# A change to a kernel

A Trainium2 kernel in Tile. Each change is traced through the code before it is run; then its result is given, and at the end why.

## The inputs

From the reference program:

~~~python
D_MODEL = 2048
BATCH = 1
SEQ = 256
DEPTH = 1
HEAD_DIM = 128
ATTN_GROUPS = ((128, 1), (512, 4), (2048, 16))
N_GROUPS = 3
ATTN_HEADS_PER_GROUP = 8
ATTN_QKV_WIDTH = N_GROUPS * ATTN_HEADS_PER_GROUP * HEAD_DIM
ATTN_OUT_WIDTH = ATTN_HEADS_PER_GROUP * HEAD_DIM
HGRN_HEADS = 8
HGRN_KEY_DIM = 128
HGRN_VAL_DIM = 128
HGRN_WIDTH = HGRN_HEADS * HGRN_KEY_DIM
HGRN_CHUNK = 64
ROPE_THETA = 10000.0
NORM_EPS = 1e-6
D_FF = -(-8 * D_MODEL // (3 * 256)) * 256
IN_COLS = 3 * ATTN_QKV_WIDTH + 4 * HGRN_WIDTH + 2 * D_MODEL
kernel_name = "hybrid_dilated_attn_hgrn2_gated_block"
_drawn_inputs = setup_inputs
def setup_inputs(seed: int = 0) -> dict:
    key = jax.random.key(seed)
    ks = jax.random.split(key, 16)
    f32 = jnp.float32
    def w(k, shape, fan_in):
        return jax.random.normal(k, shape, f32) * (fan_in ** -0.5)
    def gain(k, shape):
        return 1.0 + 0.02 * jax.random.normal(k, shape, f32)
    return {
        "x": jax.random.normal(ks[0], (BATCH, SEQ, D_MODEL), f32),
        "w_in": w(ks[1], (DEPTH, D_MODEL, IN_COLS), D_MODEL),
        "w_attn_branch": w(ks[2], (DEPTH, ATTN_OUT_WIDTH, D_MODEL), ATTN_OUT_WIDTH),
        "w_hgrn_branch": w(ks[3], (DEPTH, HGRN_HEADS * HGRN_VAL_DIM, D_MODEL), HGRN_HEADS * HGRN_VAL_DIM),
        "w_mix_out": w(ks[4], (DEPTH, D_MODEL, D_MODEL), D_MODEL),
        "hgrn_lower_bounds": 0.1 * jax.random.normal(ks[5], (DEPTH + 1, HGRN_WIDTH), f32),
        "hgrn_norm_gain": gain(ks[6], (DEPTH, HGRN_HEADS * HGRN_VAL_DIM)),
        "norm_mix_pre": gain(ks[7], (DEPTH, D_MODEL)),
        "norm_mix_post": gain(ks[8], (DEPTH, D_MODEL)),
        "w_ffn_gate_up": w(ks[9], (DEPTH, D_MODEL, 2 * D_FF), D_MODEL),
        "w_ffn_down": w(ks[10], (DEPTH, D_FF, D_MODEL), D_FF),
        "norm_ffn_pre": gain(ks[11], (DEPTH, D_MODEL)),
        "norm_ffn_post": gain(ks[12], (DEPTH, D_MODEL)),
    }
def setup_inputs(seed=0):
    import zlib
    import numpy as np
    out = dict(_drawn_inputs(seed))
    spreads = {}
    factors = {'hgrn_lower_bounds': 5.505,
     'hgrn_norm_gain': 3.56,
     'norm_mix_post': 3.467,
     'norm_ffn_pre': 3.494,
     'norm_ffn_post': 5.042}
    for name, (base, spread) in spreads.items():
        noise = np.random.default_rng([zlib.crc32(name.encode()), seed]).standard_normal(out[name].shape)
        drawn = base * np.exp(spread * noise) if base else spread * noise
        out[name] = __import__('jax').numpy.asarray(drawn.astype(out[name].dtype))
    for name, factor in factors.items():
        out[name] = (out[name] * factor).astype(out[name].dtype)
    return out
~~~

## The kernel

This version passes the check below. Parts that the changes do not touch are left out, as marked.

~~~python
from collections import deque
from contextlib import ExitStack
import numpy as np
import concourse.bacc as bacc
import concourse.bass as bass
import concourse.tile as tile
from concourse import mybir
from concourse._compat import with_exitstack
from concourse.bass_utils import run_bass_kernel_spmd
from concourse.masks import make_identity
F32 = mybir.dt.float32
F32R = mybir.dt.float32r
I32 = mybir.dt.int32
AF = mybir.ActivationFunctionType
OP = mybir.AluOpType
P = 128
S = 256
# ... lines 18 to 22 left out
HW = 1024
EPS = 1e-6
QSCALE = HD ** -0.5
LEVELS = (1, 2, 4, 8, 16, 32)
COL_Q, COL_K, COL_V = 0, 3072, 6144
COL_QR, COL_FR, COL_IR, COL_GR = 9216, 10240, 11264, 12288
COL_GA, COL_GB = 13312, 15360
# ... lines 30 to 33 left out
    k = steps.count("7")
    return [(steps[:i].count(x) + k * (x == "8"), int(x == "7")) for i, x in enumerate(steps)]
EARLY = [order(x) for x in ["88878878", "87878787"] + ["87877877"] * 6 + ["88787787", "88787878"]]
FFN = [order(x) for x in ["88878787"] + ["87877877", "87877877", "87877877", "87877877", "87877877", "87877877", "87877877", "87877877", "87877877"]]
DOWN = [[((n + 16 * j) % 22, n in by7) for n in range(KF // 2)] for j, by7 in enumerate( ([4, 6, 8, 10, 12, 14, 16, 18], [0, 2, 4, 6, 8, 10, 12, 14, 16, 18]))]
TURN = 1
# ... lines 40 to 46 stand in the diff
READY, PACE, READY_IN, READY_TWICE = {(2, 1), (2, 3), (3, 1), (3, 3), (4, 1), (4, 3), (5, 1), (5, 3), (6, 1), (6, 3), (7, 1), (7, 3), (8, 1), (8, 3), (9, 1), (9, 3), (10, 1), (10, 3), (11, 6), (11, 10), (11, 14), (12, 4), (12, 8), (12, 12), (12, 16)}, (4, 6), ((-5, 0), (2, 110)), ((2, 64),)
class Block:
    def __init__(self, kind, w, nk, col, xs, evac, pre=None, mid=None, post=None):
        self.kind, self.w, self.nk, self.col = kind, w, nk, col
        self.xs, self.evac = xs, evac
        self.pre, self.mid, self.post = pre, mid, post
# ... lines 53 to 55 left out
        self.banks, self.at, self.side = None, {}, None
class Wide:
    def __init__(self, w, cols, order, xs, seven, evac, prep=None, pre=None, post=None, turn=None):
        self.w, self.cols, self.order, self.xs, self.seven = w, cols, order, xs, seven
# ... lines 60 to 62 left out
        self.bank, self.open, self.rest, self.flip, self.at = {}, set(), None, False, {}
        self.whole = True
class Step:
    def __init__(self, block, i, unit, half):
        self.block, self.i, self.unit, self.half = block, i, unit, half
        self.raw = self.parts = None
        self.home = self.rest = self.between = self.ready = self.sums = None
        self.last = i == block.steps - 1
@with_exitstack
def tile_hybrid_block(ctx: ExitStack, tc: tile.TileContext, t, out):
# ... lines 73 to 75 left out
    stream = ctx.enter_context(tc.tile_pool(name="stream", bufs=1, reuse_waits="tile"))
    rpool = ctx.enter_context(tc.tile_pool(name="rpool", bufs=1, reuse_waits="tile"))
    hpool = ctx.enter_context(tc.tile_pool(name="hpool", bufs=1, reuse_waits="tile"))
    dram = ctx.enter_context(tc.tile_pool(name="dram", bufs=1, space=bass.MemoryType.DRAM))
# ... lines 80 to 86 left out
    def hslot(s):
        return hpool.tile([P, 2, 512], F32, tag="h", bufs=4, name=nm(s))
    psum = {n: ctx.enter_context(ExitStack()) for n in ("acc", "aux")}
# ... lines 90 to 103 left out
    def aux():
        return bank_of("aux")
    def acc_bank():
        return bank_of("acc")
    def p3(s, dtype, n, bufs, tag=None):
        return pool["now"].tile([P, n], dtype, tag=tag or s, bufs=bufs, name=nm(s))
    def four_e():
        return p3("e", F32, 2048, 1).rearrange("p (n c) -> p n c", n=4)
    def small(s, n=8, bufs=6):
        return cpool.tile([P, n], F32, tag=f"small{n}", bufs=bufs, name=nm(s))
    def mm(ps, lhsT, rhs, start, stop):
        nc.tensor.matmul(ps, lhsT, rhs, start=start, stop=stop, skip_group_check=True)
    def rsqrt_mean(dst, ss, n, bias=None):
        w = ss.shape[-1]
        v, y, a = (small(s)[:, :w] for s in ("v", "y", "a"))
        bias = bias or (eps[:, 0:1], eps[:, 1:2])
        nc.scalar.activation(y, ss, AF.Ln, scale=1.0 / n, bias=bias[0])
        nc.scalar.activation(y, y, AF.Exp, scale=-0.5)
        nc.vector.tensor_scalar(v, ss, -0.5 / n, bias[1], op0=OP.mult, op1=OP.add)
        if w == 1:
            nc.vector.scalar_tensor_tensor(out=a, in0=y, scalar=v, in1=y, op0=OP.mult, op1=OP.mult)
# ... lines 125 to 127 left out
        nc.vector.scalar_tensor_tensor(
            out=dst, in0=a, scalar=1.5, in1=y, op0=OP.add, op1=OP.mult
# ... lines 130 to 132 left out
    def enter(name):
        if name == "late":
            stage.pop_all().close()
        elif pool:
            pool["stack"].close()
        pool["stack"] = stage.enter_context(ExitStack())
        pool["now"] = pool["stack"].enter_context(
            tc.tile_pool(name=name, bufs=1, reuse_waits="tile")
        )
# ... lines 142 to 148 stand in the diff
    make_identity(nc, ident)
    nc.gpsimd.tensor_scalar(ones, ident, 0.0, 1.0, op0=OP.mult, op1=OP.add)
    eps = cpool.tile([P, 2], F32, name="eps")
    nc.gpsimd.memset(eps[:, 0:1], EPS)
    nc.gpsimd.memset(eps[:, 1:2], -0.5 * EPS)
    rowg = pool["now"].tile([48, P], F32, name="rowg")
# ... lines 155 to 157 left out
    r1c = cpool.tile([P, 2], F32, name="r1c")
    rzc = cpool.tile([P, 2], F32, name="rzc")
    r2c = cpool.tile([P, 2], F32, name="r2c")
    r3c = cpool.tile([P, 2], F32, name="r3c")
    def fslot(s):
        return pool["now"].tile([P, 1024], F32, tag="f", bufs=N_F, name=nm(s))
# ... lines 164 to 178 stand in the diff
        b.unit0 = len(units)
        blocks.append(b)
        for c in range(b.steps):
            if c % 2 == 0:
                units.append([])
            seq.append(Step(b, c, len(units) - 1, c % 2))
            units[-1].append(seq[-1])
    def add_seven(*args, flip, whole=True, stage=None, **kw):
# ... lines 187 to 189 left out
        blocks.append(b)
        for i in range(b.steps):
            seq.append(Step(b, i, len(units), 0))
            units.append([seq[-1]])
    def add_wide(w, nk, col, xs, ev):
        for i in range(2):
            add("W", w, nk, col + 256 * i, xs, both_halves(ev, i))
    def both_halves(ev, i):
        def go(banks):
            s = ptile("sum").rearrange("p (h t) -> p h t", h=2)
            for n, ps in enumerate(banks):
                nc.scalar.activation(s[:, n, :], ps[:, S:], AF.Copy)
            for n, ps in enumerate(banks):
                nc.vector.tensor_add(s[:, n, :], ps[:, :S], s[:, n, :])
            yield from ev(i, s)
        return go
    def parts(st):
        return (slice(0, 512), slice(512, 1024)) if st is seq[0] else (slice(0, 1024),)
    def load(u, half):
        if u >= len(units) or half >= len(units[u]):
            return
        st = units[u][half]
        b, i = st.block, st.i
# ... lines 213 to 216 left out
        if type(b) is Wide:
            m, by7 = b.order[i]
            for g, col in enumerate(b.cols):
                src = b.w[2 * m * P : (2 * m + 2) * P, col : col + 512]
                nc.sync.dma_start(
                    raw[:, g * 1024 : (g + 1) * 1024].rearrange("p (k c) -> p k c", k=2),
                    src.rearrange("(k p) c -> p k c", p=P),
                )
                if g == 0 and by7:
                    rows = b.w[(2 * m + 1) * P : (2 * m + 2) * P, col : col + 512]
                    nc.gpsimd.dma_start(raw[:, :512], rows, accum_op=OP.add)
            return
        st.raw = st.raw[:, half * 1024 : (half + 1) * 1024]
        rows = b.per * P
        src = b.w[i * rows : (i + 1) * rows, b.col : b.col + b.width]
        src = src.rearrange("(k p) c -> p k c", p=P)
        dst = st.raw.rearrange("p (k c) -> p k c", k=b.per)
        n = len(parts(st))
        for x in range(n):
            ks = slice(x * b.per // n, (x + 1) * b.per // n)
            nc.sync.dma_start(dst[:, ks, :], src[:, ks, :])
    def raw_slot(u):
        if any(u in x for x in extra):
            return p3("raw", F32, 2048, 1)
        return stream.tile([P, 2048], F32, tag="raw", bufs=N_RAW, name=nm("raw"))
# ... lines 242 to 250 left out
        for half in (0, 1) if len(units[u]) == 1 else (st.half,):
# ... lines 252 to 255 left out
        return stream.tile([P, 2048], F32R, tag="w", bufs=N_SPLIT, name=nm("w"))
# ... lines 257 to 260 left out
    def split(st, only=None):
# ... lines 262 to 264 left out
        raw = st.raw
# ... lines 266 to 273 left out
    def multiply(st, sides=(0, 1)):
        b, c = st.block, st.i
        wh, wl = (w.rearrange("p (k c) -> p k c", k=b.per) for w in st.parts)
        if b.banks is None:
            if b.side:
                pair = pair_of(b.side)
# ... lines 280 to 282 left out
        for s in sides:
            if s == 1 and c == 0 and b.mid:
                b.mid()
            for kk in range(b.per):
# ... lines 287 to 297 left out
                pair = [(b.banks[s], h, both), (b.banks[s][:, :S], l, xh)]
# ... lines 299 to 301 left out
        b, raw = st.block, st.raw
# ... lines 303 to 306 left out
        st.parts = hi, lo
# ... lines 308 to 318 left out
        st.sums = sums_slot(st)
# ... lines 320 to 340 left out
        st.sums = sums_slot(st)
# ... lines 342 to 371 left out
    def multiply_wide(st, sides=(0, 1), groups=(0, 1)):
        b, i = st.block, st.i
        m, by7 = b.order[i]
        def prod(key, x, w, j, last=False):
            if key not in b.bank:
                side = "aux" if b.flip == (type(key) is not tuple) else "acc"
                if b.whole:
                    keys = next(k for k in PAIRS if key in k)
                    pair = b.bank[keys] = pair_of(side)
# ... lines 381 to 437 left out
        b.rest = e
    def add_up(b):
        for keys in PAIRS[:2]:
# ... lines 441 to 468 left out
    class Split:
        def __init__(self, s, nk, slot=rslot):
# ... lines 471 to 482 left out
        def put(self, n, src, timed=False):
            self.high(n, src, timed)
            self.low(n, src, timed)
        def high(self, n, src, timed=False):
            hi = self.slots[n][:, :, 0, :]
            if timed:
                hi, src = by_side(hi), in_time(src)
            nc.scalar.activation(hi, src, AF.Copy)
        def low(self, n, src, timed=False):
            hi, lo = (self.slots[n][:, :, z, :] for z in range(2))
            if timed:
                hi, lo, src = by_side(hi), by_side(lo), in_time(src)
# ... lines 495 to 502 left out
        def turned(self, src, n0, n):
            for i in range(n):
                ps = aux()
                for kk in range(2):
                    for b in range(2):
                        at = kk * S + b * P
                        c = (2 * i + kk) * P
                        nc.tensor.transpose(ps[:, at : at + P], src[:, b, c : c + P], ident)
                yield
                self.put(n0 + i, ps.rearrange("p (k t) -> p k t", k=2))
    def transpose_in(src, gcol, dst, c, apart=False):
        ps = []
# ... lines 515 to 541 left out
        ps = aux()
# ... lines 543 to 552 left out
    evacs, turns, lanes, work, done = deque(), deque(), [deque(), deque()], deque(), []
# ... lines 554 to 576 left out
    def sumsq(dst, pieces, first=0):
# ... lines 578 to 588 left out
    def opening():
# ... lines 590 to 600 left out
        ps = aux()
# ... lines 602 to 614 left out
        nc.vector.reciprocal(e1, e1)
        nc.vector.tensor_mul(lb, e0, e1)
        nc.vector.tensor_scalar(lb1, lb, -1.0, 1.0, op0=OP.mult, op1=OP.add)
        ready.add("lb")
        yield from row_broadcast(rowb, r1c)
        for _ in range(LATER):
            yield
        for i, (j, c) in enumerate(((0, -QSCALE), (1, -QSCALE), (0, 1.0), (1, 1.0))):
            nc.vector.scalar_tensor_tensor(
                out=tabs[:, i, :].rearrange("p (two j) -> p two j", two=2),
                in0=cs[:, j, :].rearrange("p (j two) -> p two j", two=2), scalar=c,
                in1=rowb.rearrange("p (two j) -> p two j", two=2), op0=OP.mult, op1=OP.mult,
            )
    def keep_warm(n):
        ps = aux()
        for _ in range(n):
            mm(ps, warm[:, :P], warm, True, True)
    def start():
        keep_warm(WARM)
        ps = aux()
        nc.tensor.transpose(ps[:, :16], rowg[:16], ident[:16, :16])
        nc.vector.tensor_copy(colg[:, :16], ps[:, :16])
        high, low = transpose_in(xt, colg, xT, 0, True)
        for kk in range(2):
            high(kk)
            low(kk)
            split(seq[0], kk)
        keep_warm(BRIDGE - 1)
        split(seq[1])
# ... lines 644 to 650 left out
    kept = {}
    def keep(key, width):
        kept[key] = dram.tile([S, width], F32, name=nm("kept"))
        return kept[key].rearrange("(p b) c -> p b c", b=2)
    def back(dst, key, lo, hi, timed=False):
        x = kept[key]
        x = x.rearrange("(b p) c -> p b c", b=2) if timed else x.rearrange("(p b) c -> p b c", b=2)
        nc.gpsimd.dma_start(dst, x[:, :, lo:hi])
    def evac_kept(key, fn):
        def go(b):
            dst = keep(key, 1024)
            add_up(b)
            yield
            for s in range(2):
                e = b.rest[:, 2 * s : 2 * s + 2].rearrange("p g c -> p (g c)")
                nc.scalar.activation(e, e, fn, scale=r1c[:, s : s + 1])
# ... lines 667 to 673 left out
    def end_early():
        flush(evacs)
        nc.scalar.preload_act_table_set("natural_log_exp_and_others")
        enter("middle")
        attnT.append(Split("attnT", 8))
        recT.append(Split("recT", 8, None))
        for half in range(2):
            gN[half] = hslot("g")
            back(gN[half], ("g", half), 0, 512, True)
            iN[half] = hslot("v")
# ... lines 684 to 697 stand in the diff
    fT, qT, gN, iN = {}, {}, {}, {}
    def evac_f(half):
        def ev(i, src):
            while "lb" not in ready:
                yield
# ... lines 703 to 706 left out
            nc.vector.tensor_mul(in_time(d), by_side(src), by_side(by_rows(rowb, 2)))
# ... lines 708 to 710 left out
            for h in (2 * i, 2 * i + 1):
                g = 4 * half + h
                nc.vector.tensor_scalar(
                    dst[:, h, :], dst[:, h, :], lb1[:, g : g + 1], lb[:, g : g + 1],
                    op0=OP.mult, op1=OP.add,
                )
        return ev
    def evac_fq(half):
        def go(b):
            add_up(b)
            yield
            e = b.rest
            for s in range(2):
                r, sig = r1c[:, s : s + 1], ptile("sig")
                nc.scalar.activation(sig, e[:, 2 * s + 1], AF.Sigmoid, scale=r)
                nc.scalar.activation(e[:, 2 * s], e[:, 2 * s], AF.Sigmoid, scale=r)
                nc.vector.scalar_tensor_tensor(
                    out=e[:, 2 * s + 1], in0=e[:, 2 * s + 1], scalar=r, in1=sig,
                    op0=OP.mult, op1=OP.mult,
# ... lines 730 to 734 left out
    def turn_fq(half, g, e):
        def go(b):
            side = "aux" if b.flip else "acc"
            pair = pair_of(side) if b.whole else [bank_of(side) for _ in range(2)]
            dst = (fT, qT)[g][half] = rslot("fq").bitcast(F32).rearrange("p (h t) -> p h t", h=4)
            pss = [pair[:, i, :] if b.whole else pair[i] for i in range(2)]
            for i, ps in enumerate(pss):
                for kk in range(2):
                    for s in range(2):
                        at, c = kk * S + s * P, (2 * i + kk) * P
                        nc.tensor.transpose(ps[:, at : at + P], e[:, 2 * s + g, c : c + P], ident)
            for i, ps in enumerate(pss):
                ps = ps.rearrange("p (k t) -> p k t", k=2)
                if g:
                    nc.scalar.activation(in_time(dst[:, 2 * i : 2 * i + 2, :]), by_side(ps), AF.Copy)
                    continue
                for kk in range(2):
                    h = 4 * half + 2 * i + kk
                    nc.scalar.activation(
                        in_time(dst[:, 2 * i + kk : 2 * i + kk + 1, :]), by_side(ps[:, kk : kk + 1, :]),
                        AF.Identity, scale=lb1[:, h : h + 1], bias=lb[:, h : h + 1],
                    )
        return go
    def evac_qr(half, then=None):
        def ev(i, src):
# ... lines 760 to 762 left out
            s = ptile("sig").rearrange("p (h t) -> p h t", h=2)
            nc.vector.tensor_mul(in_time(d), by_side(src), by_side(by_rows(rowb, 2)))
# ... lines 765 to 771 left out
    def evac_g(half):
        def go(banks):
            while "r1c" not in ready:
                yield
            dst, there = hslot("g"), keep(("g", half), 512)
            s = [ptile("sig") for _ in banks]
            for i, ps in enumerate(banks):
                nc.scalar.activation(s[i], ps, AF.Sigmoid, scale=r1c[:, i : i + 1])
                nc.scalar.activation(dst[:, i, :], ps, AF.Copy, scale=r1c[:, i : i + 1])
            for _ in range(1 if half == 0 else 5):
                yield
            for i in range(2):
                nc.vector.tensor_mul(dst[:, i, :], dst[:, i, :], s[i])
                nc.vector.tensor_mul(
                    dst[:, i, :], dst[:, i, :], gainr[:, half * 512 : (half + 1) * 512]
# ... lines 787 to 793 left out
    def nslot(s):
        return sided(fslot(s))
    qkT, vN = {}, {}
    def evac_rope(key, o, tab, then=None):
        cos = tabs[:, tab, :]
        sin = tabs[:, tab + 1, :]
        def ev(i, src):
            if o == 0:
                slot = kslot if key[0] in (0, 3) else fslot
                qkT[key] = slot("qk").rearrange("p (h t) -> p h t", h=4)
            yield
            w = ptile("w").rearrange("p (h t) -> p h t", h=2)
            for m, n in ((0, 64), (64, 0)):
                nc.vector.tensor_mul(
                    w[m : m + 64], src[n : n + 64],
                    sin[n : n + 64, None, :].to_broadcast([64, 2, S]),
# ... lines 810 to 813 left out
            nc.vector.tensor_mul(src, src, by_rows(cos, 2))
            nc.vector.tensor_add(qkT[key][:, o : o + 2, :], src, w)
            if then:
                then()
        return ev
    attnT, recT, heads_in = [], [], {}
    def attention(pair, hh):
        head = 2 * pair + hh
# ... lines 822 to 864 stand in the diff
        done.append(head)
        yield
    def recurrence(half):
        q, f, g = qT[half], fT[half], gN[half]
        q = q.rearrange("p h t -> p (h t)")
        f = f.rearrange("p h t -> p (h t)")
        def spans(x, w):
            return x.rearrange("p (n w) -> p n w", w=w)
        kk, tot, at = fslot("kk"), fslot("tot"), fslot("at")
        nc.gpsimd.memset(at, 0.0)
        nc.vector.tensor_scalar(kk, f, -1.0, 1.0, op0=OP.mult, op1=OP.add)
        yield
        behind = []
        def step():
# ... lines 879 to 884 left out
        def over_features(x, place):
# ... lines 886 to 888 left out
            def go():
                yield
                nc.scalar.activation(hi, x, AF.Copy)
# ... lines 892 to 895 left out
                banks = [aux() for _ in range(n // 512)]
                for i, ps in enumerate(banks):
                    for j, y in enumerate((hi, lo)):
                        mm(ps, ones, y[:, i * 512 : (i + 1) * 512], j == 0, j == 1)
                for ps, there in zip(banks, place):
# ... lines 901 to 903 left out
        def put_own(i):
            return lambda ps: nc.vector.copy_predicated(
                at[:, i * 512 : (i + 1) * 512].rearrange("p (e t) -> p e t", e=4),
                ident[:, None, :].to_broadcast([P, 4, P]).bitcast(I32),
                ps.rearrange("p (e t) -> p e t", e=4),
            )
        def put(lev, w, part=None):
            mask = masks["lmask"][:, lev, :].rearrange("p (n w) -> p n w", w=1 << lev)
            if lev == 0:
                mask = mask[:, ::w, :]
            return lambda ps: nc.vector.copy_predicated(
                at.rearrange("p (e n w) -> p e n w", e=8, w=2 * w)[:, :, :, w:],
# ... lines 916 to 921 left out
        yield from step()
        nc.vector.tensor_mul(q, q, f)
        yield from step()
# ... lines 925 to 933 left out
        def products(lev, w):
            ps = aux()
            if w < 64:
                for e in range(8):
                    es = slice(e * P, (e + 1) * P)
                    mm(
# ... lines 940 to 961 left out
        for lev in range(8):
            w = 1 << lev
            if w <= BY_HAND[half]:
                by_hand(w)
                yield from step()
# ... lines 967 to 979 left out
            yield from step()
# ... lines 981 to 985 left out
            yield from step()
# ... lines 987 to 989 left out
        ath = at.rearrange("p (h t) -> p h t", h=4)
        o = fslot("o").rearrange("p (b c) -> p b c", b=2)
        for i in range(2):
            ps = aux()
            for h in range(4):
                hs = slice(h * P, (h + 1) * P)
                if i == 0:
                    mm(ps[:, hs], ath[:, h, :P], v[:, 0, hs], True, True)
                    continue
                mm(ps[:, hs], a2[:, hs], v[:, 0, hs], True, False)
                mm(ps[:, hs], ath[:, h, P:], v[:, 1, hs], False, True)
            yield
            nc.scalar.activation(o[:, i], ps, AF.Copy)
        ss, rr = small("ss"), small("rr")
        for i in range(2):
            junk = ptile("junk")
            for h in range(4):
                hs = slice(h * P, (h + 1) * P)
                nc.scalar.activation(
                    junk[:, hs], o[:, i, hs], AF.Square,
                    accum_out=ss[:, 4 * i + h : 4 * i + h + 1],
# ... lines 1011 to 1015 left out
        for i in range(2):
            for h in range(4):
                hs = slice(h * P, (h + 1) * P)
                nc.vector.scalar_tensor_tensor(
                    out=rt[:, i, hs], in0=o[:, i, hs], scalar=rr[:, 4 * i + h : 4 * i + h + 1],
                    in1=g[:, i, hs], op0=OP.mult, op1=OP.mult,
# ... lines 1022 to 1024 left out
        for j in range(2):
            ps = aux()
            for h in range(2):
                for i in range(2):
                    hs = slice((2 * j + h) * P, (2 * j + h + 1) * P)
                    nc.tensor.transpose(
                        ps[:, h * S + i * P : h * S + (i + 1) * P], rt[:, i, hs], ident
                    )
            recT[0].grow(rslot("recT"))
            recT[0].put(2 * half + j, ps.rearrange("p (h t) -> p h t", h=2), True)
            if j == 1:
                values_back(half)
                if half == 0:
                    lanes.append(deque())
            yield
    gates, bases = {}, {}
    yT = []
    part = {}
    def evac_rec_branch(j):
        def go(banks):
            part[j] = hslot("part")
# ... lines 1046 to 1049 left out
    def evac_attn_branch(j):
        def go(banks):
# ... lines 1052 to 1060 left out
            turns.append(yT[0].turned(y, 2 * j, 2))
# ... lines 1062 to 1068 left out
    def begin_late():
        flush(lanes[1])
        enter("late")
    def begin_mix():
        flush(evacs)
        nc.scalar.preload_act_table_set("natural_log_exp_and_others")
        zss.append(small("zss"))
    def beside_mix(i):
# ... lines 1077 to 1080 left out
        elif i < 4:
            j = i - 2
            if len(H7) > 4:
                gpost.append(p3("gpost", F32, (1024, 1536)[j], 1, ("act", "sum2")[j])[:, :1024])
            else:
                gpost.append(p3("gpost", F32, 1024, 3, "act"))
# ... lines 1087 to 1090 left out
        else:
            j = i - 4
            hx[j] = p3("hx", F32, 1024, 4, "so").rearrange("p (b c) -> p b c", b=2)
            nc.scalar.dma_start(hx[j], xv[:, :, j * 512 : (j + 1) * 512])
    def mix_sum(j, i, b):
        e = b.rest[:, 2 * i + j % 2]
        nc.vector.tensor_add(e, b.bank[i, j % 2], e)
    def mix_square(j, i, b):
        sq = zss[0][:, 4 * i + j : 4 * i + j + 1]
        nc.scalar.activation(ptile("junk"), b.rest[:, 2 * i + j % 2], AF.Square, accum_out=sq)
    def mix_gain(j, i, b):
        if j not in zg:
            zg[j] = sided(rslot("zg"))
        nc.vector.tensor_mul(
            zg[j][:, i, :], b.rest[:, 2 * i + j % 2],
            gpost[j // 2][:, (j % 2) * 512 : (j % 2 + 1) * 512],
        )
    def evac_mix(b):
        at = [(j, i) for i in range(2) for j in range(2)]
# ... lines 1110 to 1133 left out
    def turn_side(c, i):
        ps = acc_bank()
        at = [(2 * c + kk, slice(kk * P, (kk + 1) * P)) for kk in range(2)]
# ... lines 1137 to 1233 left out
    def second_norm():
        ss, s2 = small("ss"), small("s2")
        yield
        for n in range(8):
            j, b = n // 2, n % 2
            nc.scalar.activation(
                ptile("junk"), h_t[j][:, b, :], AF.Square,
                accum_out=ss[:, 4 * b + j : 4 * b + j + 1],
# ... lines 1242 to 1247 left out
        if len(H7) > 4:
            for n in range(len(H7) - 2):
                kept["h", n] = dram.tile([P, 1024], F32, name=nm("kept"))
# ... lines 1251 to 1254 left out
        slot = lambda: hslot("so").rearrange("p b c -> p (b c)").bitcast(F32R)
# ... lines 1256 to 1268 left out
    def turn_act(u, b):
        if len(u) == 1:
            return lambda: u[0](b)
        dst = aslot("act")
        act_t.append(dst)
        side = "aux" if b.flip else "acc"
        pair = pair_of(side) if b.whole else [bank_of(side) for _ in range(2)]
        return lambda: turn_into(dst, pair, u, b.whole)
    def turn_into(dst, pair, u, whole):
        for i in range(2):
            ps = pair[:, i, :] if whole else pair[i]
            for kk in range(2):
                for s in range(2):
                    at, c = kk * S + s * P, (2 * i + kk) * P
# ... lines 1283 to 1289 left out
    def evac_first_gate(banks):
        e = gate_t[0] = four_e()
        src = banks
        if "r2" not in ready:
# ... lines 1294 to 1296 left out
            src = e[:, 0], e[:, 2]
# ... lines 1298 to 1326 left out
    def prep_act(m, by7):
# ... lines 1328 to 1332 left out
        if by7:
# ... lines 1334 to 1339 left out
            elif m in KEPT_H:
                dst = hslot("kept").rearrange("p b c -> p (b c)").bitcast(F32R)
# ... lines 1342 to 1352 left out
    def down_sum(j, i, b):
        f = b.rest[:, 2 * i + j % 2]
        nc.vector.tensor_add(f, b.bank[i, j % 2], f)
    def down_square(j, i, b):
        sq, r2 = fss[0][:, 4 * i + j : 4 * i + j + 1], r2c[:, i : i + 1]
        nc.scalar.activation(
            ptile("junk"), b.rest[:, 2 * i + j % 2], AF.Square, scale=r2, accum_out=sq
        )
    def down_gain(j, i, b):
        if i == 0:
            fz[j] = p3("fz", F32, 1024, 4, "so").rearrange("p (b c) -> p b c", b=2)
        nc.vector.scalar_tensor_tensor(
            out=fz[j][:, i, :], in0=b.rest[:, 2 * i + j % 2], scalar=r2c[:, i : i + 1],
            in1=fpost[j // 2][:, (j % 2) * 512 : (j % 2 + 1) * 512],
            op0=OP.mult, op1=OP.mult,
# ... lines 1368 to 1376 left out
    def so_far_of(ss, i):
        b = small("base")
        nc.vector.tensor_reduce(
            b[:, 0:1], ss[:, 4 * i : 4 * i + 3], op=OP.add, axis=mybir.AxisListType.X
        )
        nc.vector.tensor_scalar(b[:, 0:1], b[:, 0:1], 1.0 / D, EPS, op0=OP.mult, op1=OP.add)
        nc.vector.tensor_scalar(b[:, 1:2], b[:, 0:1], -0.5, None, op0=OP.mult)
        return b[:, 0:1], b[:, 1:2]
    def finish(i, j):
        b = blocks[-1]
# ... lines 1387 to 1393 left out
        def store(j, lo=0, hi=512, eng=nc.sync):
            z = fz[j][:, i, lo:hi]
            nc.vector.scalar_tensor_tensor(
                out=z, in0=z, scalar=r3, in1=h_t[j][:, i, lo:hi], op0=OP.mult, op1=OP.add
# ... lines 1398 to 1406 left out
    def start_recurrence(half):
        return lambda: lanes[0].append(recurrence(half))
    def start_attention(pair):
        def go():
            work.extend(attention(pair, h) for h in range(2))
        return go
    def heads(k):
        while k not in done:
            advance_lanes()
        return attnT[0](k)
    for half in range(2):
        add("N", w_in, KD, COL_GR + 512 * half, xT, evac_g(half),
            mid=(lambda: transpose_in(xt, colg, xT, 1)) if half == 0 else None,
            post=more_x if half == 0 else None)
    def rope_block(pair, g, o):
        col, tab = (COL_K, 2) if o else (COL_Q, 0)
        then = start_attention(pair) if pair and o and g == 2 else None
        add("W", w_in, KD, col + 1024 * g + 256 * pair, xT,
            both_halves(evac_rope((pair, g), o, tab, then), 0))
# ... lines 1426 to 1428 left out
    ropes = [(pair, g, o) for pair in range(4) for g in range(3) for o in (0, 2)]
    early = [(COL_GA, ("a", 0), AF.Sigmoid), (COL_GB, ("r", 0), AF.Sigmoid),
             (COL_GA + 1024, ("a", 1), AF.Sigmoid), (COL_GB + 1024, ("r", 1), AF.Sigmoid)]
    early += [(COL_V, ("v", 0), AF.Copy), (COL_V + 1024, ("v", 1), AF.Copy), (COL_IR, "i", AF.Copy)]
    early += list(range(WIDE_FQ)) + [(COL_V + 2048, ("v", 2), AF.Copy)]
    flip = False
    for n, what in enumerate(early):
        if type(what) is int:
            cols, evac = (COL_FR + 512 * what, COL_QR + 512 * what), evac_fq(what)
        else:
            cols, evac = (what[0], what[0] + 512), evac_kept(*what[1:])
        add_seven(w_in, cols, EARLY[n], xT, lambda m: x7[m],
                  evac, flip=flip, whole=n < len(early) - 1, turn=1 if n else 6,
                  pre=({0: lambda: advance(evacs), 1: rest_of_sums}).get(n))
        if n in BESIDE:
            rope_block(*ropes.pop(0))
            blocks[-1].side = "aux" if flip else "acc"
        else:
            flip = not flip
    first_w = len(blocks)
    for half in range(WIDE_FQ, 2):
# ... lines 1450 to 1453 left out
    blocks[first_w].pre = end_early
    blocks[-3].pre = lambda: (gate_back("r", 0), gate_back("r", 1))
    for j in range(4):
        add("N", t["w_hgrn_branch"][0], 8, 512 * j, lambda k: recT[0](k), evac_rec_branch(j))
    for j, (key, n) in enumerate((("r", 2), ("a", 0), ("a", 2))):
        blocks[j - 4].pre = lambda key=key, n=n: (gate_back(key, n), gate_back(key, n + 1))
    for j in range(4):
        add("N", t["w_attn_branch"][0], 8, 512 * j, heads, evac_attn_branch(j))
    blocks[-2].pre = lambda: lanes[1].append(sums_of_y())
    blocks[-1].at[2] = begin_late
# ... lines 1464 to 1467 left out
    mix_end = len(seq) - 2
    mix_last = len(blocks) - 1
    w = w_gu = t["w_ffn_gate_up"][0]
    add("N", w, KD, 0, lambda k: hT[0](k), evac_first_gate,
        post=more_h)
    add("N", w, KD, FF, lambda k: hT[0](k), evac_first_up)
# ... lines 1474 to 1481 left out
    blocks[-2].at[4] = lambda: nc.scalar.preload_act_table_set("natural_log_exp_and_others")
    for n, st in enumerate(seq):
        st.n = n
    for j, b in enumerate(blocks[mix_last + 3 :], 1):
        b.plus = any(k == j for k, _ in READY)
    ready_in, ready_twice = (
        {blocks[first_w].unit0 + u for r in x for u in range(*r)} for x in (READY_IN, READY_TWICE)
    )
    beside = [b for b in blocks if type(b) is Block and b.side]
    ready_in |= {st.unit for st in seq if st.block in beside[:-1]}
    before = sums_before([
        st for st in seq if type(st.block) is Wide and (blocks.index(st.block) - mix_last - 2, st.i) in READY
    ])
    wide = [st.unit for st in seq if type(st.block) is Wide]
    extra.append(range(wide[0] + N_RAW, blocks[first_w].unit0, N_RAW + 1))
    first = blocks[mix_last + 3].unit0 + N_RAW + 1
    extra.append(range(first, len(units) + N_RAW + 1, N_RAW + 1))
    if len(H7) > 4:
        first_j = [b for b in blocks if b.w is w_gu and type(b) is Wide][0]
        first_j.at[4] = more_sums
        blocks[-1].at[6] = h_back
    later = []
    def ahead(n):
        sums = seq[n + 1].rest if n + 1 < len(seq) else None
        close = sums and seq[n].rest
        if sums and not close:
            next(sums)
        if n + AHEAD < len(seq):
            st = seq[n + AHEAD]
            parts = split_wide(st) if type(st.block) is Wide else iter(())
            next(parts, None)
            if type(seq[n].block) is Block and seq[n].block.side and type(st.block) is Wide and st.i == 0:
                add_weights(seq[n + AHEAD + 1])
        if type(seq[n].block) is Wide and seq[n].i == 0:
# ... lines 1516 to 1519 left out
        if n + AHEAD >= len(seq):
            return lambda: None
        if type(st.block) is Wide:
# ... lines 1523 to 1525 left out
        def rest():
# ... lines 1527 to 1530 left out
        return rest
# ... lines 1532 to 1534 left out
    load(0, 1)
    for j in range(1, 4):
        load_x(j)
        load(j, 0)
        if j < 3:
            load(j, 1)
    start()
    load(3, 1)
    for n, st in enumerate(seq):
        b, i = st.block, st.i
        if n == mix_end:
            from_mix_to_ffn(n)
        if mix_end <= n < mix_end + 5:
            continue
        if i in b.at:
            b.at[i]()
        if i == 0 and b.pre:
            b.pre()
        if n >= 2:
            rest = ahead(n)
            late = type(b) is Wide and i == b.last7 == b.steps - 1
            if not late:
                rest()
        if n >= len(seq) - 3:
            continue
        if type(b) is Wide:
# ... lines 1561 to 1564 left out
            later.clear()
# ... lines 1566 to 1579 left out
        if st.unit in ready_in:
            next(before, None)
        if st.unit in ready_twice and n % 4 == 0:
# ... lines 1583 to 1593 left out
        if st.last:
            evacs.append(b.evac(b))
            advance(evacs)
            if late:
                rest()
    flush(evacs)
    a, b, c = seq[-3:]
    for g in range(2):
        for st in (a, b):
# ... lines 1603 to 1607 left out
        for st in (a, b, c):
# ... lines 1609 to 1615 left out
def _tables():
    inv = (10000.0 ** (-np.arange(0, HD, 2) / HD)).astype(np.float32)
    ang = (np.arange(S, dtype=np.float32)[None, :] * inv[:, None]).astype(np.float64)
# ... lines 1619 to 1622 left out
    amask = np.full((P, 2, 512), 1e30, np.float32)
    j = np.arange(P)
    for par in range(2):
# ... lines 1626 to 1631 left out
    lmask = np.zeros((P, len(LEVELS), 64), np.float32)
# ... lines 1633 to 1653 left out
~~~

## The check

Each version is built for the chip and then run in the instruction-level simulator with its race detector on. The run must end, and the outputs must be finite and agree with the reference within bounds. A version can fail by a data race, a semaphore race, a deadlock, NaN or inf, wrong values, a read of memory that it has not written, or a refusal by the build. The simulator fills memory that was never written with NaN and refuses most reads of bytes that still belong to an earlier tile. Tile gives a tile its slot at its first write; tiles of one tag take their slots in the order in which the code first writes them, while other ready work may be reordered; a deadlock over slots is found when the kernel is built. The race detector takes semaphore waits and drains, with what follows from them, as order. Queue order serves between TensorE's matmuls and transposes, except in the row-tile case below; on another engine it does not order a compute instruction's write after an earlier compute instruction's read, whatever the distance. It also counts as data races, when nothing orders them, two engines on one PSUM bank and 32-partition quadrant, reads included; two matmuls from different row tiles of one tiling mode into one bank and quadrant; and two Pool instructions in which different Q7 cores both read or both write the same 16 partitions, the cores being counted from each operand's start partition. A wait on an engine's compute instruction covers its earlier compute instructions. Most reads of SBUF or PSUM bytes last written under another tensor's name are refused, padding included.

## Change 1, to the kernel above

~~~diff
--- before.py
+++ after.py
@@ -40,7 +40,7 @@
 PAIRS = ((0, 0), (0, 1)), ((1, 0), (1, 1)), ("p1", "p6"), ("p5", "p7")
 N_RAW, N_SPLIT, AHEAD, WARM, BRIDGE, LATER = 3, 3, 2, 8, 6, 16
 BY_HAND = (2, 2)
-N_F = 13
+N_F, PP = 13, 6
 BESIDE, LAG = (2, 3, 4, 5, 6, 7), 22
 WIDE_FQ, FLIP = 2, 1
 KEPT_P, KEPT, KEPT_H = (18,), (6, 10), (16,)
@@ -142,7 +142,7 @@
         pool["name"] = name
     kp = stage.enter_context(tc.tile_pool(name="kp", bufs=1, reuse_waits="tile"))
     enter("early")
-    warm = kp.tile([P, 512], mybir.dt.bfloat16, name="warm")
+    warm = pool["now"].tile([P, 512], mybir.dt.bfloat16, name="warm")
     nc.vector.memset(warm, 0.0)
     ones = cpool.tile([P, P], F32R, name="ones")
     ident = cpool.tile([P, P], F32, name="ident")
@@ -164,15 +164,15 @@
     def kslot(s):
         return kp.tile([P, 1024], F32, tag="qk", bufs=3, name=nm(s))
     def ptile(s):
-        n = {"early": 4, "middle": 5, "late": 2}[pool["name"]]
+        n = {"early": 4, "middle": 3, "late": 2}[pool["name"]]
         return pool["now"].tile([P, 512], F32, tag="p", bufs=n, name=nm(s))
-    rowb = kp.tile([P, S], F32, name="rowb")
-    cs = kp.tile([P, 2, S], F32, name="cs")
-    gainr = kp.tile([P, HW], F32, name="gainr")
+    rowb = pool["now"].tile([P, S], F32, name="rowb")
+    cs = pool["now"].tile([P, 2, S], F32, name="cs")
+    gainr = pool["now"].tile([P, HW], F32, name="gainr")
     tabs = kp.tile([P, 4, S], F32, name="tabs")
     bounds = kp.tile([P, 64], F32, name="bounds")
     lb, lb1 = bounds[:, :8], bounds[:, 8:16]
-    masks = {}
+    masks, raw_masks = {}, []
     blocks, seq, units, extra = [], [], [], []
     def add(*args, **kw):
         b = Block(*args, **kw)
@@ -684,14 +684,24 @@
             back(iN[half], "i", 512 * half, 512 * half + 512, True)
         for key, shape in (("lmask", [P, len(LEVELS), 64]), ("amask", [P, 2, 512])):
             masks[key] = pool["now"].tile(shape, F32, name=key)
-            nc.gpsimd.dma_start(masks[key], t[key])
+            if key == "lmask":
+                nc.gpsimd.dma_start(masks[key], t[key])
+        for par in range(2):
+            raw_masks.append(p3("pp", F32, 512, PP))
+            nc.gpsimd.dma_start(raw_masks[par], t["amask"][:, par, :])
         for half in range(WIDE_FQ):
             lanes[half].append(waiting((2, LAG)[half], recurrence(half)))
         start_attention(0)()
     def values_back(half):
-        for g in range(3):
-            vN[half, g] = hslot("v") if half == 0 and g < 2 else nslot("v")
-            back(vN[half, g], ("v", g), 512 * half, 512 * half + 512)
+        cols = slice(512 * half, 512 * half + 512)
+        x = [kept["v", g] for g in range(3)]
+        near = x[0].rearrange("(h j b) c -> b j h c", h=2, b=2)
+        rows = [y.rearrange("(h j b) c -> h j b c", h=2, b=2) for y in x]
+        for n in range(3):
+            dst = vN[half, n] = hslot("v") if half == 0 and n < 2 else nslot("v")
+            for i in range(2):
+                src = rows[1 + i][n - 1] if n else near[i]
+                nc.gpsimd.dma_start(dst[64 * i : 64 * i + 64], src[:, :, cols])
     def gate_back(key, j):
         gates[key, j] = nslot("gate") if (key, j) not in IN_R else sided(rslot("gate"))
         back(gates[key, j], (key, j // 2), j % 2 * 512, j % 2 * 512 + 512)
@@ -822,43 +832,81 @@
         yield
         while (head // 4, 2) not in vN:
             yield
-        for par in range(2):
+        q, k = ([qkT[pair, g][:, x + hh, :] for g in range(3)] for x in (0, 2))
+        m, p, pss = small("m"), [], []
+        def scores(par):
             own = slice(par * P, (par + 1) * P)
             ps = aux()
-            for g in range(3):
-                q, k = qkT[pair, g][:, hh, own], qkT[pair, g][:, 2 + hh, :]
-                if g == 0:
-                    mm(ps[:, :S], q, k, True, True)
-                else:
-                    mm(ps[:, P * (g + 1) : P * (g + 2)], q, k[:, own], True, True)
-            yield
-            p = ptile("p")
-            m = small("m")
+            keys = k[0].rearrange("p (b h j) -> p h b j", b=2, h=2)
+            mm(ps[:, :S], q[0][:, own], keys, True, True)
+            rest = ps[:, S:].rearrange("p (h g j) -> p g h j", h=2, g=2)
+            for g in (1, 2):
+                keys = k[g][:, own].rearrange("p (h j) -> p h j", h=2)
+                mm(rest[:, g - 1], q[g][:, own], keys, True, True)
+            pss.append(ps)
+        def exps(par):
+            p.append(p3("pp", F32, 512, PP))
             nc.vector.tensor_tensor_reduce(
-                out=p, in0=ps, in1=masks["amask"][:, par, :], scale=1.0, scalar=3e38,
-                op0=OP.add, op1=OP.min, accum_out=m[:, 0:1],
+                out=p[par], in0=pss[par], in1=masks["amask"][:, par, :], scale=1.0, scalar=3e38,
+                op0=OP.add, op1=OP.min, accum_out=m[:, par : par + 1],
             )
-            nc.scalar.activation(p, p, AF.Exp, scale=-1.0, bias=m[:, 0:1], accum_out=m[:, 1:2])
-            nc.vector.reciprocal(m[:, 2:3], m[:, 1:2])
-            nc.vector.tensor_scalar(p, p, m[:, 2:3], None, op0=OP.mult)
-            yield
-            yield
+            nc.scalar.activation(
+                p[par], p[par], AF.Exp, scale=-1.0, bias=m[:, par : par + 1],
+                accum_out=m[:, 2 + par : 3 + par],
+            )
+        def divide(par):
+            r = m[:, 4 + par : 5 + par]
+            nc.vector.reciprocal(r, m[:, 2 + par : 3 + par])
+            nc.vector.tensor_scalar(p[par], p[par], r, None, op0=OP.mult)
+        def turned(far):
             ps = aux()
-            for c in range(4):
-                cols = slice(c * P, (c + 1) * P)
-                nc.tensor.transpose(ps[:, cols], p[:, cols], ident)
-            yield
-            pt = ptile("pt")
-            nc.scalar.activation(pt, ps, AF.Copy)
-            yield
-            if pair not in heads_in:
-                heads_in[pair] = aux()
-            o = heads_in[pair][:, hh * S : (hh + 1) * S]
-            for c in range(4):
-                v = vN[head // 4, max(c - 1, 0)][:, c if c < 2 else par]
-                v = v[:, head % 4 * P : (head % 4 + 1) * P]
-                mm(o[:, own], v, pt[:, c * P : (c + 1) * P], c == 0, c == 3)
-            yield
+            for i in range(2):
+                for par in range(2):
+                    at = (2 * i + par) * P
+                    c = (2 * far + i) * P
+                    nc.tensor.transpose(ps[:, at : at + P], p[par][:, c : c + P], ident)
+            return ps
+        for par in range(2) if raw_masks else ():
+            for n in range(2):
+                at = slice(n * S, (n + 1) * S)
+                nc.scalar.activation(
+                    masks["amask"][:, par, at].rearrange("p (h c j) -> p h c j", h=2, c=2),
+                    raw_masks[par][:, at].rearrange("p (c h j) -> p h c j", h=2, c=2), AF.Copy,
+                )
+        raw_masks.clear()
+        scores(0)
+        yield
+        scores(1)
+        exps(0)
+        yield
+        exps(1)
+        divide(0)
+        yield
+        divide(1)
+        yield
+        yield
+        near = turned(False)
+        yield
+        far = turned(True)
+        yield
+        for x, ps in zip(p, (near, far)):
+            nc.scalar.activation(x, ps, AF.Copy)
+        yield
+        if pair not in heads_in:
+            heads_in[pair] = aux()
+        o = heads_in[pair][:, hh * S : (hh + 1) * S]
+        def late(x):
+            return x.rearrange("p (b h j) -> p b h j", b=2, h=2)[:, :, 1, :]
+        v = [vN[head // 4, n][:, :, head % 4 * P : (head % 4 + 1) * P] for n in range(3)]
+        mm(o, v[0][:, 0], p[0][:, :S], True, False)
+        mm(late(o), v[0][:, 1], late(p[0][:, S:]), False, False)
+        for par in range(2):
+            at = slice(par * P, (par + 1) * P)
+            mm(o[:, at], v[1][:, par], p[1][:, at], False, False)
+            late_q = slice(par * P + 64, (par + 1) * P)
+            far_q = slice(S + par * P + 64, S + (par + 1) * P)
+            mm(o[:, late_q], v[2][:, par], p[1][:, far_q], False, par == 1)
+        yield
         hi, lo, _ = attnT[0](head)
         nc.scalar.activation(hi, o, AF.Copy)
         nc.vector.tensor_sub(lo, o, attnT[0].f32(head))
~~~

### Trace

1. Hunks in order.
 (a) `N_F, PP = 13, 6`: a new constant.
 (b) `warm` moves from pool `kp` to the early pool.
 (c) Middle `ptile` bufs go 5 to 3; `rowb`, `cs`, `gainr` move to the early pool; list `raw_masks` is added.
 (d) `end_early`: `amask` is no longer loaded directly; two `pp` tiles take its halves by DMA.
 (e) `values_back`: two 64-partition DMAs per tile, with regrouped rows.
 (f) `attention`: both parities in one pass, keys split into early and late halves, new `pp` tiles, new PSUM order, five value matmul forms.

2. Moved tiles: are they read after `enter("middle")` closes the early pool? `warm` is read in `keep_warm`, whose printed calls are in `start`. `gainr` is read in `evac_g`, whose two blocks come first; `flush(evacs)` runs before `enter("middle")`. `cs` and `rowb` feed `tabs`, which stays in `kp`. `rowb` also appears in `evac_f` and `evac_qr`, whose only printed place is `for half in range(WIDE_FQ, 2)`, empty with WIDE_FQ = 2. `evac_rope` reads `tabs` only. The loads of `cs` and `gainr` are in left-out lines. No printed late reader exists.

3. Space. Leaving `kp`: 1024 + 1024 + 2048 + 4096 = 8192 bytes per partition. Early gains the same 8192, so its peak is unchanged. Middle: `pp` adds 6 × 2048 = 12288, `ptile` gives back 4096, `kp` gives back 8192: net 0. Late is entered by `stage.pop_all().close()`, which drops `kp` as well, so nothing changes there.

4. Value layout. `near` has token = 128h + 2j + b, and `near[i]` is [64 j, 2 h, c]. It lands in partitions 64i to 64i+63, so vN[.,0] has partition 64b + j and side h. For n = 1, i = 0: `rows[1][0]` is group 1, early half, [j, b, c], into partitions 0 to 63; i = 1 puts group 2 in 64 to 127. For n = 2 the half is late. Shapes [64, 2, 512] agree on both sides, and dim 0 carries the partitions. The source rows are `kept["v", g]` of 256 × 1024, as `back` read them. All six DMAs precede any reader in code, since attention spins on `(head // 4, 2) not in vN`.

5. Score layout. Columns of `qkT` are side-major: column 128b + p is token 2p + b, matching `keep`'s "(p b)". Group 0 keys "p (b h j) -> p h b j" give score column 128h + 64b + j, which equals value partition 64b + j of side h. Groups 1 and 2 give 256 + 128h + 64(g-1) + j; this equals partition 64(g-1) + j of tile 1 + h, side par. The output of the first is flat [128, 256] against [128, 2, 2, 64], with 256 elements on both; the printed code does not show the builder's shape test. All columns 0 to 511 of the bank are written before the reduction reads them.

6. Does the mask follow? Raw columns 0 to 255 are (c h j) with c the parity; the copy writes (h c j). For 256 to 511, c is the group. Both agree with step 5. The two copies per par cover all 512 columns and both pars. The first attention to pass the vN spin emits them, then `raw_masks.clear()`; its own `exps` come after, and any other head's `exps` come after in code too. Bytes of `masks["amask"]` are therefore written under that name before reads.

7. Transposes. `turned(False)`, i = h, writes column 256h + 128par + q from `p[par]` block h; `turned(True)` takes blocks 2 and 3. Both read both `p` tiles. Is `p[0]` overwritten too early? The copies into `x` are emitted after both calls, so Tile sees write-after-read on each and orders it. p[0] becomes the near weights, p[1] the far ones.

8. Value sums. The first matmul starts over all 256 columns of `o`, so their written bits are set. `late(o)` is columns 128b + 64 + j, matched with late queries of h = 1. Then `o[:, at]` takes early far keys, `late_q` takes late far keys at `S + par*128 + 64`. Each later matmul names columns already set, so it adds. For hh = 1 the start clears bits over the bank, not data, as the Trainium skill's PSUM page states; head 0's columns are finished sums by then, and stay readable. Skipped terms are early queries against late keys. They have zero weight if the mask is causal; the mask's fill is left out except its 1e30 start, and causal attention is what a decoder block of this kind needs. 1e30 gives exp of about -1e30, which is 0.

9. Statistics. `m` columns 0,1 hold minima, 2,3 sums, 4,5 reciprocals: all inside n = 8. Each is written before it is read; the accumulator writes come from DVE and ACT at distinct columns, and Tile adds the waits. The DVE reduction has one PSUM input, `pss[par]`, and one SBUF input, which is legal. All start at partition 0, so no quadrant mismatch arises.

10. `pp` slots: raw0, raw1, head 0 two, head 1 two: six. Head 2's first tile needs raw0, released by the ACT copies emitted by the first head. Head 2's second needs raw1, likewise. Head 3 needs head 0's tiles, released by its value matmuls, emitted earlier if heads run in `work` order. No cycle. `small8` has six slots: recurrence `ss`, `rr`, `v`, `y`, `a` make five, `m` six.

11. `ptile` at three: attention no longer takes `p` or `pt`. A rope evacuation holds `sum` and `w`; recurrence takes short-lived `junk`. That is three. Other users stand in left-out lines, so this is the least certain count.

12. `aux` banks. Live at once: the pair's `heads_in`, scores 0 and 1, later near and far, beside a recurrence's one or two. Scores 0 is released by `exps(0)`, which needs no later PE work except a `pp` slot; near and far are released by ACT copies. Only `heads_in` waits on later allocations, for one head. `pair_of` implies at least two banks in a side, but the exact count is left out. More than two would serve without a cycle. Bank sharing between engines is serialized by Tile, so PE and ACT on `heads_in` stay ordered.

13. Pacing. An old head took about fourteen yields, the new one about ten, so heads finish earlier in code, which does not delay release of the `qk` or `f` slots. `heads(k)` still spins on `done`, and the last yields remain.

14. Weighing. Layouts of scores, mask, weights and values agree index for index, space is neutral, and moved tiles have no printed late reader. What stays open is slot pressure in `p` and `aux`, possible only through unseen lines. The riskiest new access is the partial accumulation into `late(o)` and `late_q`; `mm(o, v[0][:, 0], p[0][:, :S], True, False)` closes it by setting every column first. The forecast is that the version passes, with a build deadlock as the likeliest alternative.

Verdict before the run: it passes the check (chance of passing: 80 in 100).

### Result

The version passed the check. It also gave the right result on a Trainium2 chip.

## Why change 1 passed

A near version deadlocked:

~~~text
DeadlockException: Deadlock detected!
Tile raw_877_6035 (needed by I-6036, InstDMACopy from kernel.py::238) is waiting for a slot of tag 'raw' of pool 'stream' (bufs=3); all of that tag's slots are held by raw_844_5817, raw_850_5876, raw_865_5952.
Tile junk_881_6062 (needed by I-6063, InstActivation from kernel.py::1053) is waiting for a slot of tag 'p' of pool 'middle' (bufs=5); all of that tag's slots are held by p_857_5911, p_863_5944, p_867_5975, p_871_6009, sum_880_6055.
If the tiles on a line above must be live at the same time, raise bufs= for their tag or give some of them another tag.
  line 1696, in kernel: with tile.TileContext(nc) as tc:
~~~

From that version to this one (the hunks that bear on the fault; 6 others are left out):

~~~diff
--- before.py
+++ after.py
@@ -42,5 +41,5 @@
 N_RAW, N_SPLIT, AHEAD, WARM, BRIDGE, LATER = 3, 3, 2, 8, 6, 16
 BY_HAND = (2, 2)
-N_F = 13
+N_F, PP = 13, 6
 BESIDE, LAG = (2, 3, 4, 5, 6, 7), 22
 WIDE_FQ, FLIP = 2, 1
@@ -166,13 +165,13 @@
         return kp.tile([P, 1024], F32, tag="qk", bufs=3, name=nm(s))
     def ptile(s):
-        n = {"early": 4, "middle": 5, "late": 2}[pool["name"]]
+        n = {"early": 4, "middle": 3, "late": 2}[pool["name"]]
         return pool["now"].tile([P, 512], F32, tag="p", bufs=n, name=nm(s))
-    rowb = kp.tile([P, S], F32, name="rowb")
-    cs = kp.tile([P, 2, S], F32, name="cs")
-    gainr = kp.tile([P, HW], F32, name="gainr")
+    rowb = pool["now"].tile([P, S], F32, name="rowb")
+    cs = pool["now"].tile([P, 2, S], F32, name="cs")
+    gainr = pool["now"].tile([P, HW], F32, name="gainr")
     tabs = kp.tile([P, 4, S], F32, name="tabs")
     bounds = kp.tile([P, 64], F32, name="bounds")
     lb, lb1 = bounds[:, :8], bounds[:, 8:16]
-    masks = {}
+    masks, raw_masks = {}, []
     blocks, seq, units, extra = [], [], [], []
     def add(*args, **kw):
@@ -689,10 +688,6 @@
                 nc.gpsimd.dma_start(masks[key], t[key])
         for par in range(2):
-            for n in range(2):
-                dst, src = (x[:, par, n * S : (n + 1) * S] for x in (masks[key], t[key]))
-                nc.gpsimd.dma_start(
-                    dst.rearrange("p (h c j) -> p h c j", h=2, c=2),
-                    src.rearrange("p (c h j) -> p h c j", h=2, c=2),
-                )
+            raw_masks.append(p3("pp", F32, 512, PP))
+            nc.gpsimd.dma_start(raw_masks[par], t["amask"][:, par, :])
         for half in range(WIDE_FQ):
             lanes[half].append(waiting((2, LAG)[half], recurrence(half)))
@@ -851,5 +846,5 @@
             pss.append(ps)
         def exps(par):
-            p.append(ptile("p"))
+            p.append(p3("pp", F32, 512, PP))
             nc.vector.tensor_tensor_reduce(
                 out=p[par], in0=pss[par], in1=masks["amask"][:, par, :], scale=1.0, scalar=3e38,
@@ -872,4 +867,12 @@
                     nc.tensor.transpose(ps[:, at : at + P], p[par][:, c : c + P], ident)
             return ps
+        for par in range(2) if raw_masks else ():
+            for n in range(2):
+                at = slice(n * S, (n + 1) * S)
+                nc.scalar.activation(
+                    masks["amask"][:, par, at].rearrange("p (h c j) -> p h c j", h=2, c=2),
+                    raw_masks[par][:, at].rearrange("p (c h j) -> p h c j", h=2, c=2), AF.Copy,
+                )
+        raw_masks.clear()
         scores(0)
         yield
~~~

The place most easily broken is the `p` tag in the middle pool. The new head keeps both score tiles from `exps` through the last value matmul, and two heads of a pair can hold four. The line that protects it is `p.append(p3("pp", F32, 512, PP))` with `PP` = 6: heads draw from their own tag.

The near version had `p.append(ptile("p"))`. Its message shows all five slots of tag `p` held by four `p_` tiles and `sum_880_6055`, while `junk_881_6062` waits and `raw_877_6035` waits in pool `stream`. Likely the instructions that would free the four head tiles sit behind those waits; the message does not name that part of the cycle.

With `pp`, the recurrence's `junk` and the ropes' `sum` and `w` have tag `p` to themselves among the printed middle-pool users, so three slots serve and 4096 bytes return. The first two `pp` tiles stage the mask; the copies before `raw_masks.clear()` end their use. Tile's slot rule and the message decide the case.

The trace in hindsight. Steps 10 and 11 decided it: attention "no longer takes p or pt", and `pp` holds six. Step 14 ranked the accumulation into `late(o)` as riskiest; the near run points to slots instead, though it names a build deadlock as the alternative.

Step 1, "five value matmul forms": the code has four forms, six matmuls. Step 13, "about ten": the new head has eleven yields outside the vN spin; the old had fourteen. Step 12, "Only `heads_in` waits on later allocations": the copy that frees the near bank overwrites `p[0]`, which `turned(True)` reads, so the near bank too is held until the far transposes have a bank.

Step 10's five small tiles count one recurrence, while `end_early` starts two. Steps 2, 11 and 12 rest partly on left-out lines; step 8 assumed a causal mask. The pass settles, for this build and these inputs, the `p`, `aux` and `small` slots, the moved tiles and the mask; the right chip result agrees on values.

To carry over. When a change makes a generator hold tiles longer across yields, count every other user of the same tag that must allocate before those tiles are released, and check whether the long-lived ones have a tag of their own.
